# A change to a kernel

A Trainium2 kernel in raw Bass. Each change is traced through the code before it is run; then its result is given, and at the end why.

## The inputs

From the reference program:

~~~python
D_MODEL = 2048
BATCH = 1
SEQ = 256
DEPTH = 2
CHUNK = 64
HEAD_DIM = 64
ROPE_THETA = 10000.0
EPS = 1e-6
NEG_INF = -1e30
A_HEADS = 8
A_BACK = 8
REL_CLIP = 128
A_WIDTH = A_HEADS * HEAD_DIM
B_HEADS = 16
B_KV_HEADS = 2
B_GROUP = B_HEADS // B_KV_HEADS
WINDOW = 128
B_BACK = WINDOW // CHUNK - 1
B_WIDTH = B_HEADS * HEAD_DIM
B_KV_WIDTH = B_KV_HEADS * HEAD_DIM
C_HEADS = 4
C_DIM = HEAD_DIM
C_VDIM = 2 * HEAD_DIM
C_WIDTH = C_HEADS * C_VDIM
Q_BLOCK = 128
MIX_WIDTH = A_WIDTH + B_WIDTH + C_WIDTH
IN_COLS = [A_WIDTH, A_WIDTH, A_WIDTH, B_WIDTH, B_KV_WIDTH, B_KV_WIDTH, C_WIDTH, C_WIDTH, C_WIDTH]
IN_WIDTH = sum(IN_COLS)
D_FF = 4 * D_MODEL
kernel_name = "hybrid_chunk_streaming_encoder"
_drawn_inputs = setup_inputs
def setup_inputs(seed: int = 0) -> dict:
    key = jax.random.key(seed)
    ks = jax.random.split(key, 20)
    f32 = jnp.float32
    def nrm(k, shape, scale):
        return jax.random.normal(k, shape, f32) * scale
    def gain(k, shape):
        return 1.0 + 0.02 * jax.random.normal(k, shape, f32)
    L = DEPTH
    return {
        "x": jax.random.normal(ks[0], (BATCH, SEQ, D_MODEL), f32),
        "norm1_g": gain(ks[1], (L, D_MODEL)),
        "w_in": nrm(ks[2], (L, D_MODEL, IN_WIDTH), D_MODEL ** -0.5),
        "a_qnorm_g": gain(ks[3], (L, HEAD_DIM)),
        "a_knorm_g": gain(ks[4], (L, HEAD_DIM)),
        "a_rel_bias": nrm(ks[5], (L, A_HEADS, 2 * REL_CLIP + 1), 0.1),
        "b_qnorm_g": gain(ks[6], (L, HEAD_DIM)),
        "b_knorm_g": gain(ks[7], (L, HEAD_DIM)),
        "b_sinks": nrm(ks[8], (L, B_HEADS), 0.5),
        "c_qnorm_g": gain(ks[9], (L, C_DIM)),
        "c_knorm_g": gain(ks[10], (L, C_DIM)),
        "c_lambda_q1": nrm(ks[11], (L, C_DIM), 0.1),
        "c_lambda_k1": nrm(ks[12], (L, C_DIM), 0.1),
        "c_lambda_q2": nrm(ks[13], (L, C_DIM), 0.1),
        "c_lambda_k2": nrm(ks[14], (L, C_DIM), 0.1),
        "c_subln_g": gain(ks[15], (L, C_VDIM)),
        "w_out": nrm(ks[16], (L, MIX_WIDTH, D_MODEL), MIX_WIDTH ** -0.5),
        "norm2_g": gain(ks[17], (L, D_MODEL)),
        "w_up": nrm(ks[18], (L, D_MODEL, D_FF), D_MODEL ** -0.5),
        "w_down": nrm(ks[19], (L, D_FF, D_MODEL), D_FF ** -0.5),
    }
def setup_inputs(seed=0):
    import zlib
    import numpy as np
    out = dict(_drawn_inputs(seed))
    spreads = {}
    factors = {'norm1_g': 3.223,
     'a_qnorm_g': 8.0,
     'a_knorm_g': 8.0,
     'a_rel_bias': 6.883,
     'b_qnorm_g': 8.0,
     'b_knorm_g': 8.0,
     'b_sinks': 8.0,
     'c_qnorm_g': 5.85,
     'c_knorm_g': 5.398,
     'c_lambda_q1': 4.092,
     'c_lambda_q2': 3.028,
     'c_lambda_k2': 2.67,
     'c_subln_g': 6.217}
    for name, (base, spread) in spreads.items():
        noise = np.random.default_rng([zlib.crc32(name.encode()), seed]).standard_normal(out[name].shape)
        drawn = base * np.exp(spread * noise) if base else spread * noise
        out[name] = __import__('jax').numpy.asarray(drawn.astype(out[name].dtype))
    for name, factor in factors.items():
        out[name] = (out[name] * factor).astype(out[name].dtype)
    return out
~~~

## The kernel

This version passes the check below. Parts that the changes do not touch are left out, as marked.

~~~python
from contextlib import ExitStack
import concourse.bass as bass
import numpy as np
from concourse import mybir
F32 = mybir.dt.float32
F32R = mybir.dt.float32r
I32 = mybir.dt.int32
ALU = mybir.AluOpType
ACT = mybir.ActivationFunctionType
AX_X = mybir.AxisListType.X
P = 128
D = 2048
SEQ = 256
DEPTH = 2
CHUNK = 64
HD = 64
EPS = 1e-6
MASKED = -8e30
RT = SEQ // P
KT = D // P
IN_W = 4352
D_FF = 4 * D
CW = 512
REL = 128
RB = 2 * REL + 1
EXT = 384
PROJ = [("Cq", 2816, 512), ("Ck", 3328, 512), ("Cv", 3840, 512), ("Bkv", 2560, 256), ("Bq0", 1536, 512),
        ("Bq1", 2048, 512), ("Aq", 0, 512), ("Ak", 512, 512), ("Av", 1024, 512)]
NPROJ = len(PROJ)
UPC = 8
QK = [0, 1, 3, 4, 5, 6, 7]
ROPED = [0, 1, 3, 4, 5]
PU = NPROJ * UPC
# ... lines 34 to 38 left out
LOOP0 = UP0 + 32
LOOPS, LOOP_UNITS = 3, 64
DOWN3 = LOOP0 + LOOPS * LOOP_UNITS
# ... lines 42 to 80 stand in the diff
NORM_STEP = {c: 8 * c + 7 + d for c, d in ((0, 5), (1, 5), (3, 5), (4, 5), (5, 5), (6, 2), (7, 2))}
NORM_AT = {s: c for c, s in NORM_STEP.items()}
STATS_AT = {8 * c + 7 + 1: c for c in QK}
EXPS_X1, EXPS_X2 = 0, {OUT_LAST[c] + 1: c for c in range(4)}
EXPS_X1_LATE = {DOWN3 + 16 + 4 * c + 4: c for c in range(3)}
G1, G1_NEXT, G2, A_GAIN, SUBLN, NLAM, SINK, NSINK, ONE, PARS = 0, 16, 32, 48, 49, 50, 51, 67, 83, 84
R_G1, R_G2, R_AQ, R_AK, R_SUB, ROWS = 0, 32, 64, 66, 68, 70
C_ID, C_MASK, C_MASKB, C_COS, C_SIN, CONSTS = 0, 128, 384, 640, 704, 768
BIG = 3.0e38
def lam_init(layer):
    return 0.8 - 0.6 * float(np.exp(-0.3 * layer))
# ... lines 92 to 98 stand in the diff
    with ExitStack() as ctx:
        def sb(name, shape, dt=F32):
            return ctx.enter_context(nc.sbuf_tensor(name, shape, dt))
        def sem(name):
            return ctx.enter_context(nc.semaphore(name))
        x = sb("x", [P, RT, D])
        xt = [sb(f"xt_{h}", [P, KT, SEQ], F32R) for h in ("hi", "lo")]
        ht = [sb(f"ht_{h}", [P, KT, SEQ], F32R) for h in ("hi", "lo")]
        raw_ring = sb("raw_ring", [P, RAWS, 2, CW])
        w_hi = sb("w_hi", [P, AHEAD, 2, CW], F32R)
        w_lo = sb("w_lo", [P, AHEAD, 2, CW], F32R)
        head_in = sb("head_in", [P, RT * CW])
        head_sq = sb("head_sq", [P, RT * CW])
# ... lines 112 to 114 left out
        v_ca = sb("v_ca", [P, RT, CW])
        v_b = sb("v_b", [P, RT, P])
        probs = sb("probs", [P, 3, 3 * P])
        probs_t = sb("probs_t", [P, 2, 3 * P])
        rows = probs_t[0:ROWS, 0, 0:P]
# ... lines 120 to 123 left out
        const = sb("const", [P, CONSTS])
# ... lines 125 to 127 left out
        par = sb("par", [P, DEPTH, PARS])
        cur = sb("cur", [P, PARS])
        x_sums = sb("x_sums", [P, 2, RT, 4])
        lam = sb("lam", [P, 2 * DEPTH])
        neg_max = sb("neg_max", [P, JOBS, RT])
        sums = sb("sums", [P, JOBS, RT])
# ... lines 134 to 136 left out
        acc = ctx.enter_context(nc.psum_tensor("acc", [P, 4, CW], F32))
        ps_s = ctx.enter_context(nc.psum_tensor("ps_s", [P, CW], F32))
        ps_p = ctx.enter_context(nc.psum_tensor("ps_p", [P, CW], F32))
        ps_v = ctx.enter_context(nc.psum_tensor("ps_v", [P, CW], F32))
# ... lines 141 to 153 stand in the diff
        normed = sem("normed")
        t_ready = sem("t_ready")
        t_free = sem("t_free")
        scored = sem("scored")
        maxed = sem("maxed")
        exped = sem("exped")
        combined = sem("combined")
        pt_ready = sem("pt_ready")
        pt_copied = sem("pt_copied")
        pv_ready = sem("pv_ready")
        pv_copied = sem("pv_copied")
        mix_ready = sem("mix_ready")
        panel_hi = sem("panel_hi")
        panel_done = sem("panel_done")
        x_squared = sem("x_squared")
        rstd_ready = sem("rstd_ready")
        relu2 = sem("relu2")
        h_hi = sem("h_hi")
# ... lines 172 to 178 stand in the diff
        dve_chain, pool_chain = sem("dve_chain"), sem("pool_chain")
        stored = sem("stored")
        sp_passed, dve_passed = sem("sp_passed"), sem("dve_passed")
# ... lines 182 to 185 left out
            def at(self, per_layer, n, per_turn=0):
                v = self.l * per_layer + n
                return v if self.i is None else v + self.i * per_turn
            def unit(self, u):
                return self.at(UNITS, u, LOOP_UNITS)
            def evictions(self, chunk):
                p = chunk % 2
                return self.at(EVICTIONS[p], before(chunk, p) + 1, LOOP_EVICTIONS)
# ... lines 194 to 219 left out
        def proj_or_out(s):
# ... lines 221 to 223 left out
            return NPROJ + c, k, CW
        def bcast(ap, shape):
            return ap.to_broadcast(shape)
        def late_chunk(s, part, c, k, lag):
            if part == "up":
                if k == lag and c > 0:
                    return c - 1, (c - 1) + (0 if s < LOOP0 else 4)
                return None
# ... lines 232 to 243 stand in the diff
                    sp.wait_ge(pool_split, pl.at(len(POOL_UNITS), POOL_UNITS.index(u - RAWS) + 1))
                else:
                    sp.wait_ge(split_done, pl.at(VECTOR_SPLITS, vector_splits(u - RAWS + 1) + RAWS, LOOP_UNITS))
                sp.sem_inc(sp_passed, 1)
                sp.dma_start(raw_ring[:, u % RAWS, :, 0:cols],
                             bass.AP(w.tensor, at, [[width, P], [P * width, 2], [1, cols]])).then_inc(raw_loaded[u % RAWS], 16)
            def mix(pl, s):
                chunk, k, cols = proj_or_out(s)
# ... lines 252 to 276 left out
            for c in range(4):
                n = CHUNKS - 4 + c
                sp.wait_ge(evicted[n % 2], Place(DEPTH - 1).evictions(n) + 1)
                sp.dma_start(out[0, :, c * CW:(c + 1) * CW].rearrange("(r p) n -> p r n", p=P),
                             x[:, :, c * CW:(c + 1) * CW]).then_inc(stored, 16)
            sp.wait_ge(stored, 16 * 4)
        @block.tensor
        def _(pe):
            def three_passes(out_ap, t_hi, t_lo, m_hi, m_lo, start, stop):
                pe.matmul(out_ap, t_hi, m_hi, start=start, stop=False, skip_group_check=True)
                pe.matmul(out_ap, t_hi, m_lo, start=False, stop=False, skip_group_check=True)
                return pe.matmul(out_ap, t_lo, m_hi, start=False, stop=stop, skip_group_check=True)
            def unit_is_split(pl, u):
                if u in POOL_UNITS:
                    pe.wait_ge(pool_split, pl.at(len(POOL_UNITS), POOL_UNITS.index(u) + 1))
# ... lines 292 to 304 stand in the diff
            def up_unit(pl, u, k, chunk):
                slot, p = u % AHEAD, chunk % 2
                if k == 0:
                    pe.wait_ge(evicted[p], pl.evictions(chunk))
                unit_is_split(pl, u)
                for j in range(2):
                    for f in range(4):
                        o = acc[:, 2 * p + f // 2, (f % 2) * SEQ:(f % 2 + 1) * SEQ]
                        hi, lo = (w[:, slot, j, f * P:(f + 1) * P] for w in (w_hi, w_lo))
                        kt = 2 * k + j
                        last = k == UPC - 1 and j == 1
# ... lines 316 to 325 left out
            def use_t(pl, s):
                use = T_USE[s]
                if use[0] == "qk":
# ... lines 329 to 332 left out
                    else:
                        blocks = [head_in[:, use[2] * CW + b * P:use[2] * CW + (b + 1) * P] for b in range(4)]
                elif use[0] in ("mix", "mixC"):
                    k = use[1]
                    pe.wait_ge(mix_ready, pl.at(7, MIX_SOURCES[k] + 1))
                    if use[0] == "mixC":
                        blocks = [mixed[:, r, b * P:(b + 1) * P] for b in (2 * (k - 6), 2 * (k - 6) + 1) for r in range(RT)]
                    else:
                        slot = QUARTER_SLOT[MIX_SOURCES[k] - 1]
                        blocks = [mixed[:, slot, r * SEQ + b * P:r * SEQ + (b + 1) * P] for b in range(2) for r in range(RT)]
# ... lines 343 to 350 stand in the diff
                pe.wait_ge(t_free, pl.at(T_USES, T_BEFORE + T_NUMBER[s]))
                transposes(blocks)
            def scores(pl, j):
                if j < 8:
                    q, k = qk_t[0], qk_t[1]
                    half, b, kb, ready = j % 2, j // 2, j // 2, 22
                elif j < 24:
                    h = j - 8
                    q, k = (qk_t[2] if h < 8 else qk_t[1]), kb_t
                    half, b, kb, ready = h % 2, (h % 8) // 2, h // 8, (46 if h < 8 else 54)
# ... lines 361 to 372 left out
            def transpose_probs(pl, f):
# ... lines 374 to 376 left out
                else:
                    pe.wait_ge(exped, pl.at(JOBS, j + 1))
                pe.wait_ge(pt_copied, pl.at(FILLS, f + 1))
                for n in range(3):
                    mm = pe.transpose(ps_p[:, n * P:(n + 1) * P], probs[:, j % 3, n * P:(n + 1) * P], ident)
                mm.then_inc(pt_ready, 1)
            def values(pl, f):
                if f < 4:
                    v, dv, chunk = [v_ca[:, t, f * P:(f + 1) * P] for t in range(RT)], P, 2
                elif f < 20:
                    g = (f - 4) // 8
                    v, dv, chunk = [v_b[:, t, g * HD:(g + 1) * HD] for t in range(RT)], HD, 3
                else:
                    v, dv, chunk = [v_ca[:, t, (f - 20) * HD:(f - 19) * HD] for t in range(RT)], HD, 8
                pe.wait_ge(proj_out, pl.at(NPROJ, chunk + 1))
                pe.wait_ge(pt_copied, pl.at(FILLS, f + 2))
                pe.wait_ge(pv_copied, pl.at(FILLS, f + 1))
                t = probs_t[:, f % 2, :]
                pe.matmul(ps_v[:, 0:dv], t[:, 0:P], v[0], start=True, stop=True)
                pe.matmul(ps_v[:, dv:2 * dv], t[:, P:2 * P], v[0], start=True, stop=False)
                pe.matmul(ps_v[:, dv:2 * dv], t[:, 2 * P:3 * P], v[1], start=False, stop=True).then_inc(pv_ready, 1)
            def mix(pl, s):
                chunk, k, cols = proj_or_out(s)
                if s < PU:
                    if chunk == 0:
                        pe.wait_ge(panel_done, pl.at(PANELS, k + 1))
                    rows_unit(pl, s, xt, (2 * k, 2 * k + 1), chunk, k == 0, k == UPC - 1, cols)
                else:
                    pe.wait_ge(panel_done, pl.at(PANELS, PANELS_BEFORE + PANEL_OF_MIX[k] + 1))
# ... lines 406 to 414 left out
            def mlp(pl, s, part, buf, c, k, n):
                if part == "up":
                    if s < LOOP0 and c == 0:
                        pe.wait_ge(panel_done, pl.at(PANELS, PANELS_BEFORE + FIRST_X2 + k + 1))
                    up_unit(pl, s, k, n)
                else:
                    if k == 0 and c % 4 == 0:
                        done = (4 if s >= DOWN3 else 0) + 2 * (buf + 1) + (8 if s >= DOWN3 else 0)
                        pe.wait_ge(h_done, pl.at(H_CHUNKS, done, 4))
                    rows_unit(pl, s, ht, (8 * buf + 2 * k, 8 * buf + 2 * k + 1), n, k == 0, k == 3, CW)
# ... lines 425 to 436 stand in the diff
        def _(act):
            def split_hi(pl, u, cols=CW):
                act.wait_ge(raw_loaded[u % RAWS], pl.at(16 * UNITS // RAWS, 16 * (u // RAWS + 1), 16 * LOOP_UNITS // RAWS))
                act.wait_ge(unit_done, pl.unit(u + 1))
                act.copy(w_hi[:, u % AHEAD, :, 0:cols], raw_ring[:, u % RAWS, :, 0:cols]).then_inc(hi_ready, 1)
            def hi_of_panel(pl, s, n=None):
                if n is None:
                    n, use, wait = pl.at(PANELS, PANELS_BEFORE + PANEL_NUMBER[s]), T_USE[s], None
                    slot = PANEL_NUMBER[s] % 2
                    act.wait_ge(t_free, pl.at(T_USES, T_BEFORE + T_NUMBER[s] + 1))
                    k = use[1]
                    dst = xt[0] if use[0] in ("x1", "x2") else ht[0]
                else:
                    slot, k, dst = n % 2, n, xt[0]
                    act.wait_ge(t_free, n + 2)
                act.copy(dst[:, 2 * k:2 * k + 2, :], panel[:, slot, :, :]).then_inc(panel_hi, 1)
            def square_x(pl, which, c, count, waits):
                for s, v in waits:
                    act.wait_ge(s, v)
                for r in range(RT):
                    if count is not None or r:
                        act.wait_ge(x_squared, r if count is None else count + r)
                    act.activation(junk, x[:, r, c * CW:(c + 1) * CW], ACT.Square,
# ... lines 460 to 466 stand in the diff
                    act.wait_ge(rstd_ready, pl.at(2, 1))
# ... lines 468 to 482 stand in the diff
                if c == 3:
                    act.copy(kb_t[:, :, :], ps_t[:, :]).then_inc(t_free, 1)
                    return
                dst = qk_t[{0: 0, 1: 1, 4: 2, 5: 1, 6: 0, 7: 1}[c]][:, :, r * P:(r + 1) * P]
                src = ps_t[:, :].rearrange("p (b q) -> p b q", b=4)
                if c == 7:
                    act.activation(dst, src, ACT.Copy, scale=cur[:, A_GAIN:A_GAIN + 1]).then_inc(t_free, 1)
                else:
                    act.copy(dst, src).then_inc(t_free, 1)
            def exponentials(pl, j):
                act.wait_ge(maxed, pl.at(JOBS, j + 2))
                s = probs[:, j % 3, :]
                act.activation(s[:, 0:P], s[:, 0:P], ACT.Exp, bias=neg_max[:, j, 0:1], scale=-1.0,
                               accum_out=sums[:, j, 0:1])
                last = act.activation(s[:, P:3 * P], s[:, P:3 * P], ACT.Exp, bias=neg_max[:, j, 1:2], scale=-1.0,
                                      accum_out=sums[:, j, 1:2])
                if 8 <= j < 24:
                    h = j - 8
                    last = act.activation(sink_e[:, h, :], neg_max[:, j, :], ACT.Exp, bias=cur[:, SINK + h:SINK + h + 1])
                last.then_inc(exped, 1)
            def copy_values(pl, f):
                act.wait_ge(pv_ready, pl.at(FILLS, f + 1))
                if f < 4:
                    dst = mixed[:, 0:2, f * P:(f + 1) * P]
                    src = ps_v[:, 0:2 * P].rearrange("p (r d) -> p r d", r=RT)
                else:
                    q = (f - 4) // 4
                    dst = mixed[:, QUARTER_SLOT[q], :].rearrange("p (r h d) -> p r h d", r=RT, h=4)[:, :, f % 4, :]
                    src = ps_v[:, 0:P].rearrange("p (r d) -> p r d", r=RT)
# ... lines 512 to 517 stand in the diff
                if s in EXPS_X2:
                    c = EXPS_X2[s]
# ... lines 520 to 533 stand in the diff
                    act.activation(mlp_t[c % 2][:, :], acc[:, 2 * (n % 2):2 * (n % 2) + 2, :].rearrange("p b n -> p (b n)"),
                                   ACT.Relu).then_inc(evicted[n % 2], 1)
                late = late_chunk(s, part, c, k, 1)
                if late is not None:
                    q, count = late
# ... lines 539 to 544 stand in the diff
                    cc = EXPS_X2[s]
                    square_x(pl, 1, cc, pl.at(16, 8 + 2 * cc), [(evicted[(NPROJ + cc) % 2], pl.evictions(NPROJ + cc) + 1)])
                if s in EXPS_X1_LATE:
# ... lines 548 to 563 stand in the diff
                act.dma_start(gains[:, :, n, :], bass.AP(g.tensor, 0, [[0, P], [HD, DEPTH], [1, HD]])).then_inc(misc_loaded, 16)
            act.dma_start(par[:, :, SINK:SINK + 16],
                          bass.AP(b_sinks.tensor, 0, [[0, P], [16, DEPTH], [1, 16]])).then_inc(misc_loaded, 16)
# ... lines 567 to 577 stand in the diff
            act.activation(lam[:, :], lam[:, :], ACT.Exp).then_inc(lam_exp, 1)
            with act.Fori(0, DEPTH) as l:
                layer_steps(act, l, mix, mlp)
        @block.vector
        def _(dve):
            links = [0]
            def link(ins):
                links[0] += 1
                ins.then_inc(dve_chain, 1)
                dve.wait_ge(dve_chain, links[0])
            def split_lo(pl, u, cols=CW):
                dve.wait_ge(hi_ready, pl.unit(u + 1))
                dve.tensor_tensor(w_lo[:, u % AHEAD, :, 0:cols], raw_ring[:, u % RAWS, :, 0:cols],
                                  w_hi[:, u % AHEAD, :, 0:cols].bitcast(F32), ALU.subtract).then_inc(split_done, 1)
# ... lines 592 to 623 left out
            def panel_lo(pl, s, n=None):
                if n is None:
                    use, slot = T_USE[s], PANEL_NUMBER[s] % 2
                    dve.wait_ge(panel_hi, pl.at(PANELS, PANELS_BEFORE + PANEL_NUMBER[s] + 1))
                    hi, lo = xt if use[0] in ("x1", "x2") else ht
                    k = use[1]
                else:
                    slot, k, (hi, lo) = n % 2, n, xt
                    dve.wait_ge(panel_hi, n + 1)
                dve.tensor_tensor(lo[:, 2 * k:2 * k + 2, :], panel[:, slot, :, :], hi[:, 2 * k:2 * k + 2, :].bitcast(F32),
                                  ALU.subtract).then_inc(panel_done, 1)
            def row_norm(pl, which):
                dve.wait_ge(x_squared, pl.at(16, 8 if which == 0 else 16))
                tot = small[:, 3, 0:RT]
                link(dve.tensor_reduce(tot, x_sums[:, which, :, :], AX_X, ALU.add))
                if which == 0:
                    rsqrt(small[:, 4, 0:RT], tot, RT, 1.0 / D)
                    dve.tensor_copy(rstd[:, 0, :], small[:, 4, 0:RT]).then_inc(rstd_ready, 1)
                else:
                    rsqrt(small[:, 4, 0:RT], tot, RT, 1.0 / D)
# ... lines 644 to 650 stand in the diff
                rsqrt(small[:, 4, 0:n], small[:, 5, 0:n], n, 1.0 / HD)
            def head_norm(pl, c):
                if c in ROPED:
                    dve.wait_ge(roped, pl.at(len(ROPED), ROPED.index(c) + 1))
                if c == 3:
                    for r in range(RT):
                        src = head_in[:, r * P:(r + 1) * P].rearrange("p (g d) -> p g d", g=2).unsqueeze(2).to_broadcast([P, 2, 2, HD])
                        f = small[:, 4, 2 * r:2 * r + 2].unsqueeze(2).unsqueeze(3).to_broadcast([P, 2, 2, HD])
                        dst = head_sq[:, r * SEQ:(r + 1) * SEQ].rearrange("p (g t d) -> p g t d", g=2, t=2)
                        last = dve.tensor_tensor(dst, src, f, ALU.mult)
# ... lines 661 to 679 left out
            def combine(pl, h):
                j = 2 * h
                dve.wait_ge(exped, pl.at(JOBS, j + 2))
                f = small[:, 6, 0:4].rearrange("p (m r) -> p m r", m=2)
                link(dve.reciprocal(f, sums[:, j:j + 2, :]))
                link(dve.tensor_scalar(small[:, 6, 2:4], small[:, 6, 2:4], cur[:, NLAM:NLAM + 1], None, ALU.mult))
                a, b = probs[:, j % 3, :], probs[:, (j + 1) % 3, :]
                parts = ((0, P), (P, 3 * P))
                dve.tensor_scalar(b[:, 0:P], b[:, 0:P], small[:, 6, 2:3], None, ALU.mult)
                link(dve.tensor_scalar(b[:, P:3 * P], b[:, P:3 * P], small[:, 6, 3:4], None, ALU.mult))
                for r, (lo, hi) in enumerate(parts):
                    last = dve.scalar_tensor_tensor(a[:, lo:hi], a[:, lo:hi], small[:, 6, r:r + 1], b[:, lo:hi], ALU.mult, ALU.add)
                last.then_inc(combined, 1)
# ... lines 693 to 695 left out
            def post_c(pl):
                dve.wait_ge(pv_copied, pl.at(FILLS, 5))
                for r in range(RT):
                    for h in range(4):
                        v = mixed[:, r, h * P:(h + 1) * P]
                        last = dve.tensor_tensor_reduce(probs[:, :, :].rearrange("p s n -> p (s n)")[:, (4 * r + h) * P:(4 * r + h + 1) * P], v, v, 1.0, 0.0,
                                                        ALU.mult, ALU.add, small[:, 6, r * 4 + h:r * 4 + h + 1])
                link(last)
                rsqrt(small[:, 3, 0:8], small[:, 6, 0:8], 8, 1.0 / P)
                v = mixed[:, 0:2, :].rearrange("p r (h d) -> p (r h) d", h=4)
                dve.tensor_tensor(v, v, small[:, 3, 0:8].unsqueeze(2).to_broadcast([P, 8, P]), ALU.mult).then_inc(mix_ready, 1)
            def quarter(pl, q):
                f = 4 + 4 * q
                dve.wait_ge(pv_copied, pl.at(FILLS, f + 5))
                j = f + 4
                den = sums[:, j:j + 4, :]
                if q < 4:
                    link(dve.tensor_tensor(den, den, sink_e[:, 4 * q:4 * q + 4, :], ALU.add))
                link(dve.reciprocal(small[:, 3, 0:8].rearrange("p (r h) -> p h r", r=RT), den))
                v = mixed[:, QUARTER_SLOT[q], :].rearrange("p (g d) -> p g d", d=HD)
# ... lines 716 to 732 stand in the diff
                    panel_v(pl, s)
                if s in NORM_AT:
# ... lines 735 to 746 stand in the diff
                        dve.wait_ge(unit_done, pl.unit(s + 1 + AHEAD))
                        dve.wait_ge(evicted[p], pl.evictions(n))
# ... lines 749 to 754 stand in the diff
                if part == "down" and k == 3:
                    p = n % 2
                    if c == 0:
                        dve.wait_ge(rstd_ready, pl.at(2, 2))
                    dve.wait_ge(unit_done, pl.unit(s + 1 + AHEAD))
                    dve.wait_ge(evicted[p], pl.evictions(n))
                    for r in range(RT):
                        v = x[:, r, (c % 4) * CW:(c % 4 + 1) * CW]
                        last = dve.scalar_tensor_tensor(v, acc[:, 2 * p + r, :], rstd[:, 1, r:r + 1], v, ALU.mult, ALU.add)
                    last.then_inc(evicted[p], 1)
                late = late_chunk(s, part, c, k, 0)
                if late is not None:
                    q, count = late
                    m = n - 1
                    dve.wait_ge(evicted[m % 2], pl.evictions(m) + 1)
                    dve.tensor_tensor(mlp_t[q % 2][:, :], mlp_t[q % 2][:, :], mlp_t[q % 2][:, :], ALU.mult).then_inc(relu2, 1)
                late = late_chunk(s, part, c, k, 2)
                if late is not None:
                    q, count = late
                    dve.wait_ge(h_hi, pl.at(H_CHUNKS, count + 1, 4))
                    v = slice(4 * q, 4 * q + 4)
                    dve.tensor_tensor(ht[1][:, v, :].rearrange("p k n -> p (k n)"), mlp_t[q % 2][:, :],
# ... lines 777 to 829 stand in the diff
                                              lam[:, 2 * l:2 * l + 1], ALU.add, ALU.subtract))
            dve.sem_clear(dve_chain)
            with dve.Fori(0, DEPTH) as l:
                links[0] = 0
                layer_steps(dve, l, mix, mlp)
                dve.sem_clear(dve_chain)
        @block.gpsimd
        def _(pool):
            links = [0]
            def link(ins):
                links[0] += 1
                ins.then_inc(pool_chain, 1)
                pool.wait_ge(pool_chain, links[0])
# ... lines 843 to 888 left out
    row = np.arange(P)[:, None] // CHUNK + 2
# ... lines 890 to 894 left out
    half = HD // 2
# ... lines 896 to 912 left out
~~~

## The check

Each version is built for the chip and then run in the instruction-level simulator with its race detector on. The run must end, and the outputs must be finite and agree with the reference within bounds. A version can fail by a data race, a semaphore race, a deadlock, NaN or inf, wrong values, a read of memory that it has not written, or a refusal by the build. The simulator fills memory that was never written with NaN and refuses most reads of bytes that still belong to an earlier tile.

## Change 1, to the kernel above

~~~diff
--- before.py
+++ after.py
@@ -42,39 +42,40 @@
 UNITS = DOWN3 + 32
 AHEAD = 4
 RAWS = 8
+FIRST_LOADS = 2
 CHUNKS = NPROJ + 4 + 48
-EVICTIONS = [(CHUNKS + 1) // 2, CHUNKS // 2]
+EVICTIONS = [(CHUNKS - 1) // 2, CHUNKS // 2]
 LOOP_EVICTIONS = 6
 POOL_UNITS = list(range(58, 92, 3))
 VECTOR_SPLITS = UNITS - len(POOL_UNITS)
 JOBS = 32
-SCORES = {**{24 + 2 * j: j for j in range(8)}, **{48 + j: 8 + j for j in range(16)}, **{70 + j: 24 + j for j in range(8)}}
+SCORES = {**{24 + 2 * j: j for j in range(8)}, **{48 + j: 8 + j for j in range(16)}, **{69 + j: 24 + j for j in range(8)}}
 EXPS = {s + 1: j for s, j in SCORES.items()}
 COMBINE = {28 + 4 * h: h for h in range(4)}
 FILLS = 28
-PROBS_T = {**{29 + 4 * h: h for h in range(4)}, **{50 + j: 4 + j for j in range(16)}, **{72 + j: 20 + j for j in range(8)}}
+PROBS_T = {**{29 + 4 * h: h for h in range(4)}, **{50 + j: 4 + j for j in range(16)}, **{71 + j: 20 + j for j in range(8)}}
 VALUES = {s + 2: f for s, f in PROBS_T.items()}
-POST_C = 44
-QUARTERS = {**{56 + 4 * q: q for q in range(4)}, 78: 4, 82: 5}
+POST_C = 45
+QUARTERS = {**{56 + 4 * q: q for q in range(4)}, 77: 4, 81: 5}
 QUARTER_SLOT = [2, 0, 1, 2, 0, 1]
-T_USE = {1: ("x1", 6), 2: ("x1", 7), 13: ("qk", 0, 0), 14: ("qk", 0, 1), 21: ("qk", 1, 0), 22: ("qk", 1, 1),
+T_USE = {**{n: ("x1", 4 + n) for n in range(4)}, 13: ("qk", 0, 0), 14: ("qk", 0, 1), 21: ("qk", 1, 0), 22: ("qk", 1, 1),
          37: ("qk", 3, 0), 45: ("qk", 4, 0), 46: ("qk", 4, 1), 47: ("mixC", 6), 48: ("mixC", 7), 53: ("qk", 5, 0),
          54: ("qk", 5, 1), 58: ("mix", 2), 59: ("qk", 6, 0), 60: ("qk", 6, 1), 62: ("mix", 3), 66: ("mix", 4),
-         67: ("qk", 7, 0), 68: ("qk", 7, 1), 70: ("mix", 5), 80: ("mix", 0), 84: ("mix", 1)}
+         67: ("qk", 7, 0), 68: ("qk", 7, 1), 70: ("mix", 5), 79: ("mix", 0), 82: ("mix", 1)}
 for _c in range(4):
     for _n in range(2):
         T_USE[OUT_LAST[_c] + 2 + _n + (1 if _c == 1 else 0)] = ("x2", 2 * _c + _n)
-for _c in range(3):
+for _c in range(2):
     for _n in range(2):
         T_USE[DOWN3 + 16 + 4 * _c + 3 + 2 + _n] = ("x1", 2 * _c + _n)
 T_STEPS = sorted(T_USE)
 T_NUMBER = {s: n for n, s in enumerate(T_STEPS)}
 T_USES = len(T_STEPS)
-T_BEFORE = 7
+T_BEFORE = 5
 PANEL_STEPS = [s for s in T_STEPS if T_USE[s][0] != "qk"]
 PANEL_NUMBER = {s: n for n, s in enumerate(PANEL_STEPS)}
 PANELS = len(PANEL_STEPS)
-PANELS_BEFORE = 6
+PANELS_BEFORE = 4
 PANEL_OF_MIX = {T_USE[s][1]: n for n, s in enumerate(PANEL_STEPS) if T_USE[s][0] in ("mix", "mixC")}
 FIRST_X2 = min(n for n, s in enumerate(PANEL_STEPS) if T_USE[s][0] == "x2")
 MIX_SOURCES = {6: 0, 7: 0, 2: 1, 3: 2, 4: 3, 5: 4, 0: 5, 1: 6}
@@ -92,7 +93,7 @@
 def vector_splits(n):
     return n - sum(u < n for u in POOL_UNITS)
 def before(n, parity):
-    return (n + 1) // 2 if parity == 0 else n // 2
+    return (n - 1) // 2 if parity == 0 else n // 2
 def encoder(nc, x_in, norm1_g, w_in, a_qnorm_g, a_knorm_g, a_rel_bias, b_qnorm_g, b_knorm_g, b_sinks, c_qnorm_g,
             c_knorm_g, c_lambda_q1, c_lambda_k1, c_lambda_q2, c_lambda_k2, c_subln_g, w_out, norm2_g, w_up, w_down,
             consts, out):
@@ -141,13 +142,16 @@
         ps_t = ctx.enter_context(nc.psum_tensor("ps_t", [P, CW], F32))
         ext_dram = nc.dram_tensor("ext_bias", (DEPTH, 8, EXT), F32, kind="Internal").ap()
         ident = const[:, C_ID:C_ID + P]
-        start_banks = [acc[:, 2, :], acc[:, 3, :], ps_s[:, :], ps_p[:, :], ps_v[:, :], ps_t[:, :]]
+        start_banks = [acc[:, n, :] for n in range(PANELS_BEFORE)]
+        def banks(n):
+            return [acc[:, 2 * (n % 2) + r, :] for r in range(RT)] if n else [ps_s[:, :], ps_p[:, :]]
         raw_loaded = [sem(f"raw_loaded{i}") for i in range(RAWS)]
         hi_ready = sem("hi_ready")
         split_done = sem("split_done")
         pool_split = sem("pool_split")
         unit_done = sem("unit_done")
         evicted = [sem("evicted0"), sem("evicted1")]
+        first_out = sem("first_out")
         proj_out = sem("proj_out")
         summed = sem("summed")
         roped = sem("roped")
@@ -172,7 +176,9 @@
         h_done = sem("h_done")
         bias_loaded = sem("bias_loaded")
         x_loaded = [sem(f"x_loaded{c}") for c in range(4)]
-        const_loaded, rows_loaded, misc_loaded, rel_loaded = (sem(f"{n}_loaded") for n in ("const", "rows", "misc", "rel"))
+        ident_loaded, g1_loaded, const_loaded, rows_loaded, misc_loaded, rel_loaded = (
+            sem(f"{n}_loaded") for n in ("ident", "g1", "const", "rows", "misc", "rel"))
+        rows_t = sem("rows_t")
         lam_dot, lam_exp = sem("lam_dot"), sem("lam_exp")
         ext_ready, ext_stored = sem("ext_ready"), sem("ext_stored")
         cur_ready = sem("cur_ready")
@@ -232,12 +238,13 @@
             if c == 0 and k == lag:
                 return 3, 3 if s < DOWN3 else 3 + 4 * LOOPS
             return None
+        def load_x(eng, c):
+            eng.dma_start(x[:, :, c * CW:(c + 1) * CW],
+                          x_in[0, :, c * CW:(c + 1) * CW].rearrange("(r p) n -> p r n", p=P)).then_inc(x_loaded[c], 16)
         block = ctx.enter_context(nc.Block())
         @block.sync
         def _(sp):
-            for c in range(4):
-                sp.dma_start(x[:, :, c * CW:(c + 1) * CW],
-                             x_in[0, :, c * CW:(c + 1) * CW].rearrange("(r p) n -> p r n", p=P)).then_inc(x_loaded[c], 16)
+            load_x(sp, 0)
             def load(pl, u, w, width, offset, cols):
                 at = sp.snap(offset)
                 if u - RAWS in POOL_UNITS:
@@ -292,13 +299,16 @@
                 else:
                     pe.wait_ge(split_done, pl.at(VECTOR_SPLITS, vector_splits(u + 1) + RAWS, LOOP_UNITS))
             def rows_unit(pl, u, src, kts, chunk, first, last, cols):
-                slot, p = u % AHEAD, chunk % 2
-                if first:
+                slot, p, bank = u % AHEAD, chunk % 2, banks(chunk)
+                if first and chunk:
                     pe.wait_ge(evicted[p], pl.evictions(chunk))
+                if first and not chunk:
+                    pe.wait_ge(maxed, pl.at(JOBS, 1))
+                    pe.wait_ge(pt_copied, pl.at(FILLS, 1))
                 unit_is_split(pl, u)
                 for j, kt in enumerate(kts):
                     for r in range(RT):
-                        mm = three_passes(acc[:, 2 * p + r, 0:cols], src[0][:, kt, r * P:(r + 1) * P],
+                        mm = three_passes(bank[r][:, 0:cols], src[0][:, kt, r * P:(r + 1) * P],
                                           src[1][:, kt, r * P:(r + 1) * P], w_hi[:, slot, j, 0:cols],
                                           w_lo[:, slot, j, 0:cols], first and j == 0, last and j == 1)
                 mm.then_inc(unit_done, 1)
@@ -343,8 +353,8 @@
                 else:
                     c = use[1] // 2
                     n = NPROJ + c if use[0] == "x2" else CHUNKS - 4 + c
-                    if use[0] == "x1" and c == 3:
-                        pe.wait_ge(evicted[0], pl.at(EVICTIONS[0], 1))
+                    if use[0] == "x1" and c >= 2:
+                        pe.wait_ge(evicted[n % 2], pl.at(EVICTIONS[n % 2], 1))
                     else:
                         pe.wait_ge(evicted[n % 2], Place(pl.l).evictions(n) + 1)
                     blocks = x_panel(use[1])
@@ -425,12 +435,16 @@
                 if s in T_USE:
                     use_t(pl, s)
             pe.sem_inc(unit_done, AHEAD)
-            pe.wait_ge(const_loaded, 16)
-            pe.wait_ge(rows_loaded, 16 * 7)
-            pe.transpose(acc[:, 0, 0:ROWS], rows, const[0:ROWS, C_ID:C_ID + ROWS]).then_inc(t_ready, 1)
+            pe.wait_ge(ident_loaded, 16)
+            pe.wait_ge(g1_loaded, 16)
+            n_g1 = DEPTH * KT
+            pe.transpose(ps_s[:, 0:n_g1], rows[0:n_g1, :], const[0:n_g1, C_ID:C_ID + n_g1]).then_inc(t_ready, 1)
             for k in range(PANELS_BEFORE):
                 pe.wait_ge(x_loaded[k // 2], 16)
                 transposes(x_panel(k), start_banks[k])
+                if k == 1:
+                    pe.wait_ge(rows_loaded, 16 * 4)
+                    pe.transpose(ps_v[:, 0:ROWS], rows, const[0:ROWS, C_ID:C_ID + ROWS]).then_inc(rows_t, 1)
             with pe.Fori(0, DEPTH) as l:
                 layer_steps(pe, l, mix, mlp)
         @block.scalar
@@ -460,7 +474,7 @@
                                    accum_out=x_sums[:, which, r, c:c + 1]).then_inc(x_squared, 1)
             def evict_proj(pl, c):
                 name, _, cols = PROJ[c]
-                p = c % 2
+                p, bank = c % 2, banks(c)
                 act.wait_ge(unit_done, pl.unit(8 * c + 8 + AHEAD))
                 if c == 0:
                     act.wait_ge(ext_stored, 16)
@@ -468,15 +482,15 @@
                 for r in range(RT):
                     scale = rstd[:, 0, r:r + 1]
                     if name == "Bkv":
-                        act.activation(head_sq[:, r * P:(r + 1) * P], acc[:, 2 * p + r, 0:P], ACT.Square, scale=scale)
-                        act.activation(head_in[:, r * P:(r + 1) * P], acc[:, 2 * p + r, 0:P], ACT.Copy, scale=scale)
-                        dst, src = v_b[:, r, :], acc[:, 2 * p + r, P:2 * P]
+                        act.activation(head_sq[:, r * P:(r + 1) * P], bank[r][:, 0:P], ACT.Square, scale=scale)
+                        act.activation(head_in[:, r * P:(r + 1) * P], bank[r][:, 0:P], ACT.Copy, scale=scale)
+                        dst, src = v_b[:, r, :], bank[r][:, P:2 * P]
                     else:
                         dst = v_ca[:, r, :] if name in ("Cv", "Av") else head_in[:, r * CW:(r + 1) * CW]
-                        src = acc[:, 2 * p + r, :]
+                        src = bank[r]
                         if name not in ("Cv", "Av"):
                             act.activation(head_sq[:, r * CW:(r + 1) * CW], src, ACT.Square, scale=scale)
-                    act.activation(dst, src, ACT.Copy, scale=scale).then_inc(proj_out if r == 0 else evicted[p], 1)
+                    act.activation(dst, src, ACT.Copy, scale=scale).then_inc(proj_out if r == 0 else evicted[p] if c else first_out, 1)
             def copy_qk(pl, s):
                 _, c, r = T_USE[s]
                 act.wait_ge(t_ready, pl.at(T_USES, T_BEFORE + T_NUMBER[s] + 1))
@@ -512,6 +526,10 @@
                 act.copy(dst, src).then_inc(pv_copied, 1)
             def mix(pl, s):
                 u = s + AHEAD
+                if s - 1 in PANEL_NUMBER:
+                    hi_of_panel(pl, s - 1)
+                if s in EXPS:
+                    exponentials(pl, EXPS[s])
                 split_hi(pl, u, PROJ[u // UPC][2] if u < PU else CW)
                 if s == EXPS_X1:
                     square_x(pl, 0, 3, pl.at(16, 6), [(evicted[0], pl.at(EVICTIONS[0], 1))])
@@ -520,14 +538,10 @@
                     square_x(pl, 1, c, pl.at(16, 8 + 2 * c), [(evicted[(NPROJ + c) % 2], pl.evictions(NPROJ + c) + 1)])
                 if s < PU and s % UPC == UPC - 1:
                     evict_proj(pl, s // UPC)
-                if s in EXPS:
-                    exponentials(pl, EXPS[s])
                 if s in VALUES:
                     copy_values(pl, VALUES[s])
                 if s in T_USE and T_USE[s][0] == "qk":
                     copy_qk(pl, s)
-                if s - 1 in PANEL_NUMBER:
-                    hi_of_panel(pl, s - 1)
             def activations(pl, s, part, c, k, n):
                 if part == "up" and k == UPC - 1:
                     act.wait_ge(unit_done, pl.unit(s + 1 + AHEAD))
@@ -539,6 +553,8 @@
                     act.wait_ge(relu2, pl.at(H_CHUNKS, count + 1, 4))
                     act.copy(ht[0][:, 4 * q:4 * q + 4, :].rearrange("p k n -> p (k n)"), mlp_t[q % 2][:, :]).then_inc(h_hi, 1)
             def mlp(pl, s, part, buf, c, k, n):
+                if s - 1 in PANEL_NUMBER:
+                    hi_of_panel(pl, s - 1)
                 split_hi(pl, s + AHEAD)
                 activations(pl, s, part, c, k, n)
                 if s in EXPS_X2:
@@ -548,16 +564,18 @@
                     cc = EXPS_X1_LATE[s]
                     m = CHUNKS - 4 + cc
                     square_x(pl, 0, cc, pl.at(16, 16 + 2 * cc), [(evicted[m % 2], pl.evictions(m) + 1)])
-                if s - 1 in PANEL_NUMBER:
-                    hi_of_panel(pl, s - 1)
-            act.dma_start(const[:, :], consts).then_inc(const_loaded, 16)
-            for g, row in ((norm1_g, R_G1), (norm2_g, R_G2)):
-                act.dma_start(rows[row:row + DEPTH * KT, :], g.rearrange("l (k p) -> (l k) p", p=P)).then_inc(rows_loaded, 16)
+            act.dma_start(const[:, C_ID:C_ID + P], consts[:, C_ID:C_ID + P]).then_inc(ident_loaded, 16)
+            act.dma_start(rows[R_G1:R_G1 + DEPTH * KT, :], norm1_g.rearrange("l (k p) -> (l k) p", p=P)).then_inc(g1_loaded, 16)
+            load_x(act, 1)
+            act.dma_start(rows[R_G2:R_G2 + DEPTH * KT, :], norm2_g.rearrange("l (k p) -> (l k) p", p=P)).then_inc(rows_loaded, 16)
             for g, row in ((a_qnorm_g, R_AQ), (a_knorm_g, R_AK)):
-                for half in range(2):
-                    act.dma_start(rows[row:row + DEPTH, half * HD:(half + 1) * HD], g).then_inc(rows_loaded, 16)
+                act.dma_start(rows[row:row + DEPTH, :].rearrange("l (t d) -> l t d", t=2),
+                              bass.AP(g.tensor, 0, [[HD, DEPTH], [0, 2], [1, HD]])).then_inc(rows_loaded, 16)
             act.dma_start(rows[R_SUB:R_SUB + DEPTH, :], c_subln_g).then_inc(rows_loaded, 16)
+            load_x(act, 2)
+            load_x(act, 3)
             act.dma_start(head_sq[0:DEPTH * 8, 0:RB], a_rel_bias.rearrange("l h n -> (l h) n")).then_inc(rel_loaded, 16)
+            act.dma_start(const[:, C_MASK:CONSTS], consts[:, C_MASK:CONSTS]).then_inc(const_loaded, 16)
             for n, g in enumerate((c_lambda_q1, c_lambda_k1, c_lambda_q2, c_lambda_k2)):
                 act.dma_start(head_in[:, n * P:(n + 1) * P], bass.AP(g.tensor, 0, [[0, P], [1, P]])).then_inc(misc_loaded, 16)
             for n, g in enumerate((c_qnorm_g, c_knorm_g, b_knorm_g, b_qnorm_g)):
@@ -567,11 +585,11 @@
             act.sem_inc(pv_copied, 1)
             start = Place(0)
             for n in range(PANELS_BEFORE):
-                if n < AHEAD:
-                    split_hi(start, n)
                 hi_of_panel(start, None, n)
-            for c in range(3):
-                square_x(start, 0, c, 2 * c if c else None, [(x_loaded[c], 16)])
+                split_hi(start, n)
+                if n:
+                    c = n - 1
+                    square_x(start, 0, c, 2 * c if c else None, [(x_loaded[c], 16)] + ([] if c else [(rows_t, 1)]))
             act.wait_ge(ext_ready, 1)
             act.dma_start(ext_dram.rearrange("l h n -> (l h) n"), head_sq[0:DEPTH * 8, 0:EXT]).then_inc(ext_stored, 16)
             act.wait_ge(lam_dot, 1)
@@ -644,7 +662,10 @@
                     dve.tensor_tensor(rstd[:, 1, :], small[:, 4, 0:RT], small[:, 4, 0:RT], ALU.mult).then_inc(rstd_ready, 1)
             def head_sums(pl, c):
                 n = 4 if c == 3 else 16
-                dve.wait_ge(evicted[c % 2], pl.evictions(c) + 1)
+                if c:
+                    dve.wait_ge(evicted[c % 2], pl.evictions(c) + 1)
+                else:
+                    dve.wait_ge(first_out, pl.l + 1)
                 dve.tensor_reduce(small[:, 5, 0:n], head_sq[:, 0:n * HD].rearrange("p (g d) -> p g d", d=HD), AX_X,
                                   ALU.add).then_inc(summed, 1)
                 dve.wait_ge(summed, pl.at(len(QK), QK.index(c) + 1))
@@ -716,17 +737,23 @@
                 dve.tensor_tensor(v, v, small[:, 3, 0:8].unsqueeze(2).to_broadcast([P, 8, HD]), ALU.mult).then_inc(mix_ready, 1)
             def mix(pl, s):
                 u = s + AHEAD
+                if s - 1 in PANEL_NUMBER:
+                    panel_lo(pl, s - 1)
+                if s in COMBINE:
+                    combine(pl, COMBINE[s])
+                if s == POST_C:
+                    post_c(pl)
+                if s in QUARTERS:
+                    quarter(pl, QUARTERS[s])
                 if u not in POOL_UNITS:
                     split_lo(pl, u, PROJ[u // UPC][2] if u < PU else CW)
                 if s == 0:
                     dve.tensor_copy(cur[:, :], par[:, pl.l, :]).then_inc(cur_ready, 1)
                     dve.wait_ge(cur_ready, pl.l + 1)
-                if s == 2:
+                if s == 5:
                     row_norm(pl, 0)
                 if s in SCORES:
                     mask_and_max(pl, SCORES[s])
-                if s in COMBINE:
-                    combine(pl, COMBINE[s])
                 if s in PROBS_T:
                     copy_probs(pl, PROBS_T[s])
                 if s in T_USE and T_USE[s][0] != "qk":
@@ -735,12 +762,6 @@
                     head_norm(pl, NORM_AT[s])
                 if s in STATS_AT:
                     head_sums(pl, STATS_AT[s])
-                if s == POST_C:
-                    post_c(pl)
-                if s in QUARTERS:
-                    quarter(pl, QUARTERS[s])
-                if s - 1 in PANEL_NUMBER:
-                    panel_lo(pl, s - 1)
                 for c in range(4):
                     if OUT_LAST[c] == s:
                         n, p = NPROJ + c, (NPROJ + c) % 2
@@ -749,6 +770,8 @@
                         v = x[:, :, c * CW:(c + 1) * CW]
                         dve.tensor_tensor(v, acc[:, 2 * p:2 * p + 2, :], v, ALU.add).then_inc(evicted[p], 1)
             def mlp(pl, s, part, buf, c, k, n):
+                if s - 1 in PANEL_NUMBER:
+                    panel_lo(pl, s - 1)
                 split_lo(pl, s + AHEAD)
                 if s == UP0 + 2:
                     row_norm(pl, 1)
@@ -777,53 +800,52 @@
                                       ht[0][:, v, :].bitcast(F32).rearrange("p k n -> p (k n)"), ALU.subtract).then_inc(h_done, 1)
                 if s in PANEL_NUMBER:
                     panel_v(pl, s)
-                if s - 1 in PANEL_NUMBER:
-                    panel_lo(pl, s - 1)
-            dve.sem_inc(split_done, RAWS)
-            dve.sem_inc(maxed, 1)
-            dve.sem_inc(pt_copied, 1)
+            dve.sem_inc(split_done, FIRST_LOADS)
             dve.memset(bias_t[0:CHUNK, :, 0:CHUNK], MASKED)
             dve.memset(par[:, :, ONE:ONE + 1], 1.0)
-            dve.wait_ge(const_loaded, 16)
             dve.wait_ge(t_ready, 1)
-            dve.tensor_copy(par[:, 0, G1:G1 + KT], acc[:, 0, R_G1:R_G1 + KT]).then_inc(t_free, 1)
+            dve.tensor_copy(par[:, :, G1:G1 + KT], ps_s[:, 0:DEPTH * KT].rearrange("p (l k) -> p l k", l=DEPTH)).then_inc(t_free, 1)
             dve.wait_ge(t_free, 1)
             start = Place(0)
             panel_v(start, None, 0)
-            split_lo(start, 0)
+            dve.sem_inc(split_done, RAWS - FIRST_LOADS)
+            panel_v(start, None, 1)
+            for n in range(PANELS_BEFORE):
+                panel_lo(start, None, n)
+                if n == 0:
+                    dve.sem_inc(maxed, 1)
+                    dve.sem_inc(pt_copied, 1)
+                split_lo(start, n)
+                if n + 2 < PANELS_BEFORE:
+                    panel_v(start, None, n + 2)
+                if n == 1:
+                    dve.wait_ge(rel_loaded, 16)
+                    link(dve.tensor_scalar(head_sq[0:DEPTH * 8, 0:RB], head_sq[0:DEPTH * 8, 0:RB], 8.0, None, ALU.mult))
+                    dve.tensor_copy(head_sq[0:DEPTH * 8, RB:EXT], bcast(head_sq[0:DEPTH * 8, RB - 1:RB], [DEPTH * 8, EXT - RB])).then_inc(ext_ready, 1)
+                if n == 2:
+                    dve.wait_ge(misc_loaded, 16 * 9)
+                    for l in range(DEPTH):
+                        for m in range(2):
+                            a, b = (head_in[:, n * P + l * HD:n * P + (l + 1) * HD] for n in (2 * m, 2 * m + 1))
+                            last = dve.tensor_tensor_reduce(head_in[:, CW + (2 * l + m) * HD:CW + (2 * l + m + 1) * HD], a, b, 1.0, 0.0,
+                                                            ALU.mult, ALU.add, lam[:, 2 * l + m:2 * l + m + 1])
+                    last.then_inc(lam_dot, 1)
+            dve.wait_ge(rows_t, 1)
+            def both(first, n):
+                return ps_v[:, first:first + DEPTH * n].rearrange("p (l k) -> p l k", l=DEPTH)
+            dve.tensor_copy(par[:, :, G2:G2 + KT], both(R_G2, KT))
+            link(dve.tensor_copy(par[:, :, A_GAIN:A_GAIN + 1], both(R_AQ, 1)))
+            dve.tensor_tensor(par[:, :, A_GAIN:A_GAIN + 1], both(R_AK, 1), par[:, :, A_GAIN:A_GAIN + 1], ALU.mult)
             for l in range(DEPTH):
                 nxt = min(l + 1, DEPTH - 1)
-                if l:
-                    dve.tensor_copy(par[:, l, G1:G1 + KT], acc[:, 0, R_G1 + l * KT:R_G1 + (l + 1) * KT])
-                dve.tensor_copy(par[:, l, G1_NEXT:G1_NEXT + KT], acc[:, 0, R_G1 + nxt * KT:R_G1 + (nxt + 1) * KT])
-                dve.tensor_copy(par[:, l, G2:G2 + KT], acc[:, 0, R_G2 + l * KT:R_G2 + (l + 1) * KT])
-                link(dve.tensor_copy(par[:, l, A_GAIN:A_GAIN + 1], acc[:, 0, R_AQ + l:R_AQ + l + 1]))
-                dve.tensor_tensor(par[:, l, A_GAIN:A_GAIN + 1], acc[:, 0, R_AK + l:R_AK + l + 1], par[:, l, A_GAIN:A_GAIN + 1], ALU.mult)
-                last = dve.tensor_scalar(par[:, l, SUBLN:SUBLN + 1], acc[:, 0, R_SUB + l:R_SUB + l + 1], 1.0 - lam_init(l), None, ALU.mult)
-            link(last)
-            for c in range(4):
+                dve.tensor_copy(par[:, l, G1_NEXT:G1_NEXT + KT], ps_v[:, R_G1 + nxt * KT:R_G1 + (nxt + 1) * KT])
+                dve.tensor_scalar(par[:, l, SUBLN:SUBLN + 1], ps_v[:, R_SUB + l:R_SUB + l + 1], 1.0 - lam_init(l), None, ALU.mult)
+            link(dve.tensor_scalar(par[:, :, NSINK:NSINK + 16], par[:, :, SINK:SINK + 16], -1.0, None, ALU.mult))
+            dve.wait_ge(t_free, 1 + PANELS_BEFORE)
+            for c, parity in ((2, 1), (3, 0)):
                 dve.wait_ge(x_loaded[c], 16)
-            dve.sem_inc(evicted[0], 1)
-            for n in range(PANELS_BEFORE):
-                if n:
-                    panel_v(start, None, n)
-                panel_lo(start, None, n)
-                if 0 < n < AHEAD:
-                    split_lo(start, n)
-                if n == 1:
-                    dve.wait_ge(t_free, 3)
-                    dve.sem_inc(evicted[1], 1)
-            dve.wait_ge(rel_loaded, 16)
-            link(dve.tensor_scalar(head_sq[0:DEPTH * 8, 0:RB], head_sq[0:DEPTH * 8, 0:RB], 8.0, None, ALU.mult))
-            dve.tensor_copy(head_sq[0:DEPTH * 8, RB:EXT], bcast(head_sq[0:DEPTH * 8, RB - 1:RB], [DEPTH * 8, EXT - RB])).then_inc(ext_ready, 1)
-            dve.wait_ge(misc_loaded, 16 * 9)
-            for l in range(DEPTH):
-                for m in range(2):
-                    a, b = (head_in[:, n * P + l * HD:n * P + (l + 1) * HD] for n in (2 * m, 2 * m + 1))
-                    last = dve.tensor_tensor_reduce(head_in[:, CW + (2 * l + m) * HD:CW + (2 * l + m + 1) * HD], a, b, 1.0, 0.0,
-                                                    ALU.mult, ALU.add, lam[:, 2 * l + m:2 * l + m + 1])
-            last.then_inc(lam_dot, 1)
-            dve.tensor_scalar(par[:, :, NSINK:NSINK + 16], par[:, :, SINK:SINK + 16], -1.0, None, ALU.mult)
+                dve.sem_inc(evicted[parity], 1)
+            dve.wait_ge(const_loaded, 16)
             dve.wait_ge(lam_exp, 1)
             for l in range(DEPTH):
                 link(dve.scalar_tensor_tensor(par[:, l, NLAM:NLAM + 1], lam[:, 2 * l + 1:2 * l + 2], -lam_init(l),
~~~

### Trace

1. The diff in order:
 - Constants: `FIRST_LOADS = 2`; `EVICTIONS[0]` and `before(n, 0)` drop chunk 0.
 - Schedule: A scores move to steps 69..76, A probs transposes to 71..78, `POST_C` to 45, quarters 4 and 5 to 77 and 81, mix 0 and 1 to 79 and 82. x1 panels 4..7 sit at steps 0..3, and two late chunks replace three. `T_BEFORE = 5`, `PANELS_BEFORE = 4`.
 - PSUM and semaphores: `start_banks` is acc 0..3. `banks(0)` is ps_s, ps_p. New semaphores are `first_out`, `ident_loaded`, `g1_loaded`, `rows_t`.
 - Loads: x chunk 0 on SP, chunks 1..3 on ACT; const is split in two; 4 DMAs of gain rows signal `rows_loaded`.
 - PE: `rows_unit` uses `bank`; use_t tests `c >= 2`; g1 rows go to ps_s, all rows to ps_v.
 - ACT: `evict_proj` uses `bank`; exponentials and `hi_of_panel` move ahead of `split_hi`; the start loop changes.
 - DVE: `head_sums` waits `first_out`; combine, post_c, quarter and panel_lo move to the front; `row_norm(0)` goes to step 5; the prologue is rewritten.

2. Eviction counts. CHUNKS = 61. Even chunks 2..60 number 30 = (61-1)//2, odd ones 30. `before(2,0)`=0, `before(4,0)`=1, `before(60,0)`=29. Layer 0 chunk 2 waits evicted[0] >= 1, the prologue increment. Layer 1 chunk 2 waits 31 = 1+30. Chunk 1 waits evicted[1] >= 1, later 31. Does any printed line still use `evictions(0)`? `rows_unit` tests `first and chunk`, `head_sums` tests `if c`, and `evict_proj` increments `evicted[p] if c else first_out`. Printed uses are consistent. The Pool code is left out.

3. Chunk 0 in ps_s and ps_p. Layer 0 waits `maxed` >= 1 and `pt_copied` >= 1, raised by DVE after `panel_lo(0)`, which follows `dve.wait_ge(t_free, 1)` on the ps_s copy. Layer 1 waits 33 and 29: all 32 jobs and 28 fills of layer 0 are past. ACT reads these banks at step 7. PE first writes ps_s again at step 24, after copied q and k that depend through `first_out`, `summed` and `normed` on that eviction; ps_p follows at 29. No bank is shared at one time.

4. Prologue transposes. `t_ready` gets 1 for g1 and 4 for panels: 5 = T_BEFORE; `rows_t` is separate. `t_free` gets 1 from the G1 copy and 4 from panels, matching `act.wait_ge(t_free, n + 2)` and `1 + PANELS_BEFORE`. Panels 0..3 use four distinct acc banks. DVE raises evicted[1] and evicted[0] only after `t_free` >= 5, so projections cannot overwrite them. Panel slot n%2: `panel_v(n+2)` comes after `panel_lo(n)`, which waited `panel_hi`, so ACT's read of the slot is ordered before its reuse.

5. Rows. `rows_loaded` counts norm2, aq, ak, sub: 4 x 16, the value PE waits for. The g1 transpose takes [32,128] to ps_s[:,0:32], l-major, as `"p (l k) -> p l k"` reads it. `both(64,1)` reads columns 64,65; both(66,1) the next two. The A_GAIN multiply has one PSUM input and one SBUF input, and the copy before it is linked. ps_v is next written by values f=0, which waits `pt_copied` >= 2, a DVE increment after these reads. Rows lie in probs_t; ACT's first square waits `rows_t`, so a scratch there is covered too. The source step of 0 in the gain DMA is a repeat on the source, which the Trainium skill's DMA page permits.

6. Could the prologue deadlock? SP: load u waits split_done >= u+1 (vector_splits(-7) = -7, plus 8). Two loads go, then 6 more after panel 0: total 8 = RAWS. ACT runs hi(0), split(0), hi(1), split(1), square 0, hi(2). DVE runs v0, v1, lo0, split0, v2, lo1, split1, v3, rel. hi(2) needs v2, which needs split_hi(0), already issued. `rows_t` needs only PE and DMAs issued earlier by ACT. misc_loaded has 4+4+1 = 9. lam_dot precedes ACT's exp, which precedes `lam_exp`. Closed. The inner generator's `n` does not change the outer `n`.

7. x readiness. x1 panels 4,5 have c=2, n=59, odd; 6,7 have n=60, even. `((2, 1), (3, 0))` raises exactly those after the matching x_loaded. In layer 1 the wait of 31 covers chunks 59 and 60. `square_x` for c=3 waits evicted[0]. Late x1 c=0,1 wait evictions(57), (58)+1. Panels: 4+8+8+4 = 24; the last four become k=0..3 of the next layer, and k waits 24l+k+1. The even total keeps the slots alternating. The lines in `panel_v` choosing G1 or G1_NEXT are left out; a choice by step stays right.

8. Constants arrive in two parts. PE waits `ident_loaded`; DVE waits `const_loaded` before the loop. Its masks are read later. Pool's rope lines are left out.

9. A values: does an earlier schedule uncover v_ca? Av is evicted at ACT step 71; `proj_out` is raised with r = 0, and r = 1 follows. Values f=20 at step 73 reads `v[1]` too. exped for j=24 is now at step 70, j=25 at the front of 71, both before that eviction, where the old order put j=24's after it. At step 73 PE also transposes f=22 (j=26), which waits exped >= 27, from ACT step 72, after both Av copies. If the transpose is issued ahead of values in a step, the order holds. That order sits in left-out lines of PE's mix; the functions are defined scores, transpose_probs, values. A suspicion that stays possible, not shown.

10. Other A moves. scores(24) at 69 follows qk copies at 67, 68. Quarter 4 at 77 needs fills 20..23, values at 73..76. Quarter 5 at 81 needs 24..27, values 77..80. mix 0 at PE 79 waits mix_ready 6, from step 77; mix 1 at 82 waits 7, from 81. Slot 0 is rewritten at 73, after its transpose at 62, through `pv_ready`. Slot 1 at 77 follows 66.

11. Moves inside a step. Exponentials at s wait the mask of s-1, combine waits exps of s-1 (27 for 28), quarter waits copies of s-1, hi and lo wait panel_v of s-1. All of these need only units up to s-1, whose splits were issued four steps before. Splits for s+4 can therefore stand behind them: no cycle. combine(1) at 32 uses slots 2 and 0, mask j=4 slot 1. post_c at 45 takes probs after fill 3's transpose at 41 and before j=8 at 48. `row_norm(0)` at 5 precedes ACT's `rstd_ready` wait at 7 and head_sums(0) at 8, which reuses small[4].

12. Forecast. The riskiest new access is values f=20 reading Av's second row block; the exped wait of the transpose in the same step closes it if issued first. Next is Pool's or panel_v's left-out text. No printed line gives a fault, so a pass is expected.

Verdict before the run: it passes the check (chance of passing: 77 in 100).

### Result

The version failed with a data race.

~~~text
RaceCondition: Single-core race (core 0)
READ(v_ca) without proper synchronization with prior op WRITE(v_ca) which is Activation instruction #255, but this READ is only synchronized with Activation instructions through #254.
Prior Instruction I-8671 : ACT Activation out=[dt.float32@v_ca_set+512:[[1024, 128], [1, 512]]] in=[dt.float32@acc_set+512:[[2048, 128], [1, 512]], 0, dt.float32@rstd_set+1:[[4, 128], [1, 1]], 0] func=ActivationFunctionType.Copy  update:S[evicted0]++1
Current Instruction I-4178 :  PE Matmult out=[dt.float32@ps_v_set+64:[[512, 128], [1, 64]]] in=[dt.float32@v_ca_set+512:[[1024, 128], [1, 64]], dt.float32@probs_t_set+256:[[768, 128], [1, 128]]] start_tensor_calc=False stop_tensor_calc=True tile_size=(128, 128) tile_position=(0, 0)  update:S[pv_ready]++1
~~~

## Trying a fix

Step 9 found this access. The offsets `v_ca_set+512`, `ps_v_set+64` and `probs_t_set+256` belong to the PE read, fill 20; ACT #255, with `evicted0`, is Av's r = 1 copy. #254 is the r = 0 copy that `proj_out` signals, so the hoped-for transpose order did not cover the read.

~~~diff
--- before.py
+++ after.py
@@ -399,5 +399,5 @@
                 else:
                     v, dv, chunk = [v_ca[:, t, (f - 20) * HD:(f - 19) * HD] for t in range(RT)], HD, 8
-                pe.wait_ge(proj_out, pl.at(NPROJ, chunk + 1))
+                pe.wait_ge(evicted[chunk % 2], pl.evictions(chunk) + 1)
                 pe.wait_ge(pt_copied, pl.at(FILLS, f + 2))
                 pe.wait_ge(pv_copied, pl.at(FILLS, f + 1))
~~~

The new wait is met by the r = 1 copy for chunks 2, 3 and 8: counts 2, 3 and 5 in layer 0, plus 30 in layer 1. Later increments follow PE's own waits before chunks 4, 5 and 10, so none races. ACT evicts Av at step 71, needing only issued PE units, so no cycle is expected at step 73. Left-out Pool or `panel_v` lines could still hide a second fault. Chance of passing: 82 in 100.

The patched version passed the check.

The pass confirms that waiting for `evicted` removes the reported pair; the patched version was not run on a chip. The patch cures the fault. The wait for `proj_out` gave way to the stronger one, so the matmuls on `v[0]` also wait for the second copy, which they do not read. For chunks 2 and 3 the change was not tested alone. No printed line waits on `proj_out` any more, but its increment in `evict_proj` could go only if no left-out line waits on it either.

## Why change 1 failed

Before the change A scores started at 70 and ACT's `mix` called `exponentials` after `evict_proj`, so j=24's exponential stood after both Av copies in ACT step 71, and PE's f=20 transpose, by waiting for it, covered both copies. The rule is the Trainium skill's overview: engines are ordered only through semaphores. A chip has the same missing edge and may read stale `v_ca`; intervening matmuls may hide it by timing (not run).

The trace in hindsight. Step 9 reached the exact hazard, then leaned on f=22's transpose wait, "If the transpose is issued ahead of values in a step, the order holds", without any printed line for that order. Step 12 turned this into "No printed line gives a fault", which is false: the printed increment `proj_out if r == 0` disagrees with a matmul on `v[1]`. The other printed waits in `values` do not help: `pt_copied` 22 comes from fill 20, whose exponential is at step 70, and `pv_copied` 21 follows fill 19. The transposes at 71 and 72 wait only for exponentials issued before Av's copies. An incidental cover removed by the change should have weighed as a fault. Step 9's `exped` 27 is the right count but, by the message, did not protect f=20; the patched version passes with a wait that does not rest on it. Step 6 has a smaller slip, which did not cause the failure: `rows_t` does not need only PE and ACT's DMAs, since PE first waits for `x_loaded[0]`, which SP's load raises.

To carry over. When a change moves a consumer, or the instructions whose semaphores it relies on, check that some wait ahead of the consumer, its own or an earlier one on its engine, counts an increment ordered after the last of the writes it reads. Where the cover came from another wait only by step order, work it out again for the new order.
